# A change to a kernel

A Trainium2 kernel in raw Bass for eight cores. Each change is traced through the code before it is run; then its result is given, and at the end why.

## The inputs

From the reference program:

~~~python
D_MODEL = 1024
BATCH = 8
SEQ = 2048
DEPTH = 1
DEC_BATCH = 128
DEC_SEQ = 8
PAST_LEN = 16384
RET_HEADS = 4
RET_DK = 128
RET_DV = 128
RET_QK_W = RET_HEADS * RET_DK
RET_V_W = RET_HEADS * RET_DV
RET_CHUNK = 128
ROPE_BASE = 10000.0
SSM_W = D_MODEL // 2
SSM_GROUP = 16
SSM_GROUPS = SSM_W // SSM_GROUP
SSM_STATE = 64
DT_MIN = 1e-3
DT_MAX = 1e-1
D_FF = 4 * D_MODEL
N_BRANCH = 2
EPS = 1e-6
IN_SPLITS = (RET_QK_W, 2 * RET_QK_W, 2 * RET_QK_W + RET_V_W, 2 * RET_QK_W + 2 * RET_V_W,
             2 * RET_QK_W + 2 * RET_V_W + SSM_W, 2 * RET_QK_W + 2 * RET_V_W + SSM_W + D_MODEL)
IN_COLS = 2 * RET_QK_W + 2 * RET_V_W + SSM_W + N_BRANCH * D_MODEL
def setup_inputs(seed: int = 0) -> dict:
    key = jax.random.key(seed)
    ks = jax.random.split(key, 28)
    f32 = jnp.float32
    nrm = lambda k, shape, s: jax.random.normal(k, shape, f32) * s
    n_idx = jnp.arange(SSM_STATE, dtype=f32)
    lam_re = -0.5 + nrm(ks[10], (DEPTH, SSM_GROUPS, SSM_STATE), 0.01)
    lam_im = math.pi * n_idx[None, None, :] + nrm(ks[11], (DEPTH, SSM_GROUPS, SSM_STATE), 0.01)
    log_dt = jax.random.uniform(ks[12], (DEPTH, SSM_GROUPS), f32, math.log(DT_MIN), math.log(DT_MAX))
    return {
        'x_prompt': nrm(ks[0], (BATCH, SEQ, D_MODEL), 1.0),
        'x_sample': nrm(ks[1], (DEC_BATCH, DEC_SEQ, D_MODEL), 1.0),
        'c_prompt': nrm(ks[2], (BATCH, D_MODEL), 1.0),
        'c_sample': nrm(ks[3], (DEC_BATCH, D_MODEL), 1.0),
        'state_ret': nrm(ks[4], (DEPTH, DEC_BATCH, RET_HEADS, RET_DK, RET_DV), 1.0),
        'state_ssm_re': nrm(ks[5], (DEPTH, DEC_BATCH, SSM_GROUPS, SSM_STATE), 0.5),
        'state_ssm_im': nrm(ks[6], (DEPTH, DEC_BATCH, SSM_GROUPS, SSM_STATE), 0.5),
        'w_ada': nrm(ks[7], (DEPTH, D_MODEL, 6 * D_MODEL), D_MODEL ** -0.5),
        'b_ada': nrm(ks[8], (DEPTH, 6 * D_MODEL), 0.02),
        'norm1_g': 1.0 + nrm(ks[9], (DEPTH, D_MODEL), 0.02),
        'norm2_g': 1.0 + nrm(ks[13], (DEPTH, D_MODEL), 0.02),
        'w_in': nrm(ks[14], (DEPTH, D_MODEL, IN_COLS), D_MODEL ** -0.5),
        'ssm_lambda_re': lam_re,
        'ssm_lambda_im': lam_im,
        'ssm_log_dt': log_dt,
        'ssm_b_re': nrm(ks[15], (DEPTH, SSM_GROUPS, SSM_STATE, SSM_GROUP), (2 * SSM_GROUP) ** -0.5),
        'ssm_b_im': nrm(ks[16], (DEPTH, SSM_GROUPS, SSM_STATE, SSM_GROUP), (2 * SSM_GROUP) ** -0.5),
        'ssm_c_re': nrm(ks[17], (DEPTH, SSM_GROUPS, SSM_GROUP, SSM_STATE), (2 * SSM_STATE) ** -0.5),
        'ssm_c_im': nrm(ks[18], (DEPTH, SSM_GROUPS, SSM_GROUP, SSM_STATE), (2 * SSM_STATE) ** -0.5),
        'ssm_d': nrm(ks[19], (DEPTH, SSM_GROUPS, SSM_GROUP), 1.0),
        'w_glu': nrm(ks[20], (DEPTH, SSM_W, SSM_W), SSM_W ** -0.5),
        'w_br': nrm(ks[21], (DEPTH, RET_V_W, D_MODEL), RET_V_W ** -0.5),
        'w_bs': nrm(ks[22], (DEPTH, SSM_W, D_MODEL), SSM_W ** -0.5),
        'w_out': nrm(ks[23], (DEPTH, D_MODEL, D_MODEL), D_MODEL ** -0.5),
        'w_up': nrm(ks[24], (DEPTH, D_MODEL, D_FF), D_MODEL ** -0.5),
        'w_down': nrm(ks[25], (DEPTH, D_FF, D_MODEL), D_FF ** -0.5),
        'norm_f_g': 1.0 + nrm(ks[26], (D_MODEL,), 0.02),
    }
~~~

## The kernel

This version passes the check below. Parts that the changes do not touch are left out, as marked.

~~~python
import math
from contextlib import ExitStack
import numpy as np
import concourse.bass as bass
import concourse.mybir as mybir
from concourse.bass_utils import run_bass_kernel_spmd
F32 = mybir.dt.float32
BF16 = mybir.dt.bfloat16
I32 = mybir.dt.int32
AF = mybir.ActivationFunctionType
ALU = mybir.AluOpType
MUL, ADD, SUB = ALU.mult, ALU.add, ALU.subtract
# ... lines 13 to 19 left out
KB = 1024
class Arena:
# ... lines 22 to 25 left out
    def at(self, off):
        self.off = off
    def alloc(self, free_shape, dt):
# ... lines 29 to 33 left out
        assert self.off + nb <= self.cap, ("arena overflow", self.off, nb, self.cap)
# ... lines 35 to 64 left out
    for T in range(NT):
# ... lines 66 to 93 left out
def build_program(cd):
# ... lines 95 to 136 left out
    kdd = dint("kdd", [16, 32, 240], BF16)
    es = ExitStack()
    with es:
# ... lines 140 to 142 left out
        AR = Arena(nc, es, "arena", 211456)
        def bank(b):
            return PS[:, 512 * b:512 * (b + 1)]
        def bankbf(b):
            return PS[:, 512 * b:512 * (b + 1)].bitcast(BF16)
# ... lines 148 to 162 left out
        assert AR.off <= 5 * KB, AR.off
        R_A, R_B, R_C, R_G, R_D, R_S5, WK = 5 * KB, 21 * KB, 37 * KB, 45 * KB, 77 * KB, 81 * KB, 117 * KB
        AR.at(R_A)
        wQK = AR.alloc([8, 1024], BF16)
        AR.at(R_B)
        wVG = AR.alloc([8, 1024], BF16)
        AR.at(R_C)
        wU = AR.alloc([8, 512], BF16)
        AR.at(R_A)
# ... lines 172 to 174 left out
        AR.at(R_G)
        adaA = AR.alloc([8, 2048], BF16)
        AR.at(R_G)
        adaB = [AR.alloc([8, 512], BF16) for _ in range(2)]
        R0b = AR.alloc([16, 4, 128], BF16)
        AR.at(R_G)
        wG = AR.alloc([8, 2048], BF16)
        AR.at(R_D)
        wglu = AR.alloc([4, 512], BF16)
        AR.at(R_D)
        dI = AR.alloc([512], F32)
        AR.at(R_S5)
        Wst = AR.alloc([2, 16, 128], BF16)
# ... lines 188 to 192 left out
        AR.at(R_S5 + 8 * KB)
        Wall = AR.alloc([2, 16, 128], BF16)
        tC = [AR.alloc([16, 32], F32) for _ in range(4)]
        AR.at(WK)
# ... lines 197 to 233 left out
        AR.at(SPEC)
# ... lines 235 to 251 left out
        AR.at(WK)
# ... lines 253 to 256 left out
        tB = [AR.alloc([64], F32) for _ in range(4)]
        PW = AR.alloc([2, 9, 16], F32)
        PWr = AR.alloc([2, 8, 16], F32)
        EB = AR.alloc([2, 16, 16], F32)
        tL_at = AR.off
        tL = [AR.alloc([1024], F32) for _ in range(2)]
        Cl = AR.alloc([2, 16, 8, 16], F32)
        assert AR.off <= SETE, (AR.off, SETE)
        AR.at(tL_at)
        cTf = AR.alloc([136], F32)
        cTt = AR.alloc([136], F32)
        lamr, lami, ldt = s5c[:, 0:16], s5c[:, 16:32], s5c[:, 32:48]
# ... lines 269 to 275 stand in the diff
        htmp = yg.rearrange("p a b -> p (a b)").bitcast(F32)
        AR.at(R_G + 16 * KB)
        gts = [AR.alloc([512], F32) for _ in range(2)]
        gtb = [AR.alloc([512], F32) for _ in range(4)]
        wup_at = [R_C] + [R_S5 + 8 * KB * i for i in range(4)] + [S5W + 8 * KB * i for i in range(3)]
        wup = []
        for a in wup_at:
            AR.at(a)
            wup.append(AR.alloc([4 * D], BF16))
        AR.at(R_A)
        wdnL = AR.alloc([16, D], BF16)
        AR.at(R_G)
# ... lines 288 to 290 left out
        AR.at(WK)
# ... lines 292 to 294 left out
        assert AR.off <= S5W
        AR.at(R_D)
        R0f = [AR.alloc([4, 128], F32) for _ in range(2)]
        AR.at(R_S5 + 32 * KB)
        yo = AR.alloc([D], F32)
        AR.at(SPEC)
# ... lines 301 to 309 left out
        AR.at(S5W + 24 * KB)
# ... lines 311 to 314 left out
        d_s5p = sem("d_s5p")
# ... lines 316 to 321 left out
        m_evA = sem("m_evA")
# ... lines 323 to 329 left out
        t_dve = sem("t_dve")
        t_pool = sem("t_pool")
        t_wst = sem("t_wst")
        t_wstc = sem("t_wstc")
        t_CL = sem("t_CL")
        t_K = sem("t_K")
        t_Kd = sem("t_Kd")
        t_Ka = sem("t_Ka")
        t_tz = sem("t_tz")
        t_Tp = sem("t_Tp")
        d_kd = sem("d_kd")
# ... lines 341 to 357 left out
        r_rt = sem("r_rt")
        r_qr = sem("r_qr")
        r_vb = sem("r_vb")
        r_tg = sem("r_tg")
        r_gs = sem("r_gs")
# ... lines 363 to 439 left out
        d_gt2 = sem("d_gt2")
        f_up = sem("f_up")
        f_rl = sem("f_rl")
        f_hid = sem("f_hid")
        f_dn = sem("f_dn")
        f_dh = sem("f_dh")
        f_ga = sem("f_ga")
        f_x2 = sem("f_x2")
        f_yo = sem("f_yo")
        d_y = sem("d_y")
        d_R0f = d_rot
        g_Vm = sem("g_Vm")
# ... lines 452 to 458 stand in the diff
        S_IT = [7, 9, 12, 14, 16, 18, 20, 22]
        def s_begun(it):
            return S_IT.index(it) if it in S_IT else None
        def s_ended(it):
            return s_begun(it - 2)
        CB = (0, 2, 1, 3)
        def glu_of(it):
            for u, i0 in ((0, 13), (1, 18), (2, 23), (3, 27)):
                if i0 <= it < i0 + 4:
                    return u, it - i0
            return None, 0
        IT_GLUD = 22
# ... lines 471 to 476 left out
        def pe_program(e):
# ... lines 478 to 486 left out
            def front(n, b):
                e.wait_ge(n_xn, n + 1)
                for k in range(8):
                    ins = e.transpose(out=bankbf(b)[:, k * 128:(k + 1) * 128], in_=xn[:, k * 128:(k + 1) * 128], identity=identb)
                ins.then_inc(n_tp, 1)
            def front_1(T):
                if T == 0:
                    e.wait_ge(c_ident, 2)
                if T >= 1:
                    e.wait_ge(n_hT, T)
                if T >= 3:
                    e.wait_ge(r_Pm, T - 2)
                front(T, 5)
            def qk_1(T):
                hT = hT2[T % 2]
                e.wait_ge(n_hT, T + 1)
                e.wait_ge(d_wQK, 16)
# ... lines 504 to 511 stand in the diff
                        e.wait_ge(e_st, 5)
                    for k in range(8):
                        ins = e.matmul(bank(j), lhsT=hT[:, k, :], rhs=wQK[:, k, j * 512:(j + 1) * 512], start=k == 0, stop=k == 7)
                    ins.then_inc(r_z, 1)
            def vg_1(T):
                hT = hT2[T % 2]
                e.wait_ge(d_wVG, 16)
                for j in range(2):
                    if T >= 1:
                        if j == 0:
# ... lines 522 to 530 stand in the diff
                        e.wait_ge(e_gl, 1 + j)
                    for k in range(8):
                        ins = e.matmul(bank(2 + j), lhsT=hT[:, k, :], rhs=wVG[:, k, j * 512:(j + 1) * 512], start=k == 0, stop=k == 7)
                    ins.then_inc(r_z, 1)
            def u_1(T):
                hT = hT2[T % 2]
                e.wait_ge(d_wU, 16)
                if T >= 1:
                    e.wait_ge(r_uT, T)
                for c in range(4):
                    for k in range(8):
                        ins = e.matmul(bank(6)[:, c * 128:(c + 1) * 128], lhsT=wU[:, k, CB[c] * 128:(CB[c] + 1) * 128], rhs=hT[:, k, :], start=k == 0, stop=k == 7)
                ins.then_inc(r_u, 1)
# ... lines 544 to 547 left out
            def qkT_1(T):
# ... lines 549 to 553 left out
                for h in range(4):
                    e.transpose(out=bankbf(4)[:, h * 128:(h + 1) * 128], in_=qr[:, h, :], identity=identb)
                for h in range(4):
                    ins = e.transpose(out=bankbf(4)[:, (4 + h) * 128:(5 + h) * 128], in_=kr[:, h, :], identity=identb)
                ins.then_inc(r_bt, 1)
            def retT_1(T, b):
# ... lines 560 to 564 left out
                for h in range(4):
                    ins = e.transpose(out=bankbf(b)[:, h * 128:(h + 1) * 128], in_=retf[:, h, :], identity=identb)
# ... lines 567 to 573 left out
            def ret_1(T):
# ... lines 575 to 577 left out
                e.wait_ge(r_vb, T + 1)
# ... lines 579 to 617 left out
                    e.wait_ge(m_evB, j)
                e.wait_ge(r_retf, j + 1)
                e.wait_ge(d_adaB[j % 2], 16 * (j // 2 + 1))
                w = adaB[j % 2]
                if j < 4:
                    for k in range(8):
                        ins = e.matmul(bank(7)[0:17, :], lhsT=cTb[:, k, :], rhs=w[:, k, :], start=k == 0, stop=k == 7)
                else:
                    for mi in range(4):
                        for k in range(8):
                            ins = e.matmul(bank(7)[:, mi * 17:(mi + 1) * 17], lhsT=w[:, k, mi * 128:(mi + 1) * 128], rhs=cTb[:, k, :], start=k == 0, stop=k == 7)
                ins.then_inc(m_mmB, 1)
            def tables_wst(part):
# ... lines 631 to 648 stand in the diff
                    gl = g % 16
                    o = bank(b)[0:16, gi * 128:(gi + 1) * 128]
                    e.matmul(o[:, 0:112], lhsT=EB[hs, 0, gl, :], rhs=Cl[hs, 0, gl, 1:8, :].rearrange("p l m -> p (l m)"), start=True, stop=False)
                    e.matmul(o[:, 0:112], lhsT=EB[hs, 1, gl, :], rhs=Cl[hs, 1, gl, 1:8, :].rearrange("p l m -> p (l m)"), start=False, stop=True)
                    e.matmul(o[:, 112:128], lhsT=EB[hs, 0, gl, :], rhs=Cr[hs, gl, :], start=True, stop=False)
                    ins = e.matmul(o[:, 112:128], lhsT=EB[hs, 1, gl, :], rhs=Cni[hs, gl, :], start=False, stop=True)
                ins.then_inc(t_K, 1)
            def state_S5(s, b):
                u, hf = s // 2, s % 2
                e.wait_ge(d_U8[hf], 16 * (u + 1))
                if s == 0:
                    e.wait_ge(t_wstc, 4)
                for part in range(2):
                    for gi in range(8):
                        gl = hf * 8 + gi
                        for gh in range(2):
                            hs = slice(64 * gh, 64 * gh + 64)
                            ins = e.matmul(bank(b + part)[hs, gi * 64:(gi + 1) * 64], lhsT=Wst[:, part, gl, hs], rhs=U8[hf][:, gh, gi, :], start=True, stop=True)
# ... lines 667 to 684 left out
            def state_S5d():
                e.wait_ge(d_U8d, 16)
                e.wait_ge(r_rt, 2 * (PD + 2) + 2)
                for part in range(2):
                    for gl in range(16):
                        for gh in range(2):
                            hs = slice(64 * gh, 64 * gh + 64)
                            c = part * 256 + gl * 16
                            ins = e.matmul(bank(0)[hs, c:c + 16], lhsT=Wst[:, part, gl, hs], rhs=U8d[:, gl // 8 * 16 + gh * 8 + gl % 8, :], start=True, stop=True)
                ins.then_inc(e_D, 1)
            def out_S5d():
                e.wait_ge(e_Sp, 1)
                e.wait_ge(r_vb, PD + 5)
                e.wait_ge(r_gs, PD + 5)
# ... lines 699 to 701 left out
                    for gh, hs in H2:
                        e.matmul(o[gh], lhsT=Toep[:, gh * 16 + gl, :], rhs=U8d[:, gl // 8 * 16 + gh * 8 + gl % 8, :], start=True, stop=False)
                    for gh, hs in H2:
                        e.matmul(o[gh], lhsT=CL[hs, 0, gl, :], rhs=SpD[hs, 0, gl, :], start=False, stop=False)
                    for gh, hs in H2:
                        ins = e.matmul(o[gh], lhsT=CL[hs, 1, gl, :], rhs=SpD[hs, 1, gl, :], start=False, stop=True)
                ins.then_inc(e_y, 1)
            def glu(u, m, b):
                e.wait_ge(d_ssm, 16 * (u + 1))
                e.wait_ge(d_wglu, 16)
                for c in range(4):
                    ins = e.matmul(bank(b), lhsT=wglu[:, CB[c], CB[m] * 128:(CB[m] + 1) * 128], rhs=ssmU[u][:, c, :], start=c == 0, stop=c == 3)
# ... lines 714 to 723 stand in the diff
                    mod_B(T - 2)
                if 13 <= T <= 16:
                    e.wait_ge(r_retf, T - 1)
                    if T >= 14:
                        e.wait_ge(p_tgl, T - 13)
                    glu(0, T - 13, 7)
                vg_1(T)
                if T >= 1:
                    scores_1(T - 1)
                if T >= 2:
                    retT_1(T - 2, 4)
# ... lines 735 to 745 stand in the diff
                    state_S5(s_begun(T), 0)
                if s_ended(T) is not None:
                    e.wait_ge(r_vb, T + 1)
                    e.wait_ge(r_gs, T + 1)
                    out_S5(s_ended(T), 2)
                if T == PD + 1:
                    ret_dec()
                if T == PD + 2:
                    state_S5d()
                if T == PD + 4:
                    out_S5d()
            def gate_r(T):
# ... lines 758 to 760 left out
                for hh in range(2):
                    if T >= 1:
                        e.wait_ge(p_ms, 2 * (T - 1) + 1 + hh)
                    else:
                        e.wait_ge(r_rt, 2 * NT - 1 + hh)
# ... lines 766 to 772 left out
            def gate_s(T):
                hT = hT2[(T + 1) % 2]
                for hh in range(2):
                    if T >= 1:
                        e.wait_ge(p_ts, 2 * (T - 1) + 1 + hh)
                    else:
                        e.wait_ge(r_vb, NT)
                        e.wait_ge(r_gs, NT)
# ... lines 781 to 955 left out
        def act_program(e):
            e.wait_ge(d_s5c, 16)
            e.activation(out=tA[0], in_=ldt, func=AF.Exp).then_inc(t_exp, 1)
            e.wait_ge(t_dve, N_LDT)
# ... lines 960 to 962 left out
            e.wait_ge(t_dve, N_ANG)
# ... lines 964 to 974 left out
            def front_hT(n, b, scale_, shift_, dst):
                e.wait_ge(n_tp, n + 1)
                for k in range(8):
                    ins = e.activation(out=dst[:, k, :], in_=bankbf(b)[:, k * 128:(k + 1) * 128], func=AF.Identity, scale=scale_[:, k, 0:1], bias=shift_[:, k, 0:1])
# ... lines 979 to 986 left out
            def vb_1(T):
# ... lines 988 to 993 left out
                e.copy(out=vbd if T == PD else vb2[T % 2], in_=bank(2)).then_inc(r_vb, 1)
# ... lines 995 to 999 left out
            def qkT_1(T):
# ... lines 1001 to 1006 left out
                e.copy(out=qkT.rearrange("p a b -> p (a b)"), in_=bankbf(4)).then_inc(r_qkT, 1)
            def retT_1(T, b):
# ... lines 1009 to 1011 left out
                e.copy(out=retT2[T % 2].rearrange("p a b -> p (a b)"), in_=bankbf(b)[:, 0:512]).then_inc(r_retT, 1)
            def uT_1(T):
                u, j = unit_of(T)
                e.wait_ge(r_u, T + 1)
                src = bank(6).rearrange("p (c t n) -> p c t n", c=4, t=8)
                if u is None:
                    e.copy(out=uTd.rearrange("p c (t n) -> p c t n", t=8), in_=src).then_inc(r_uT, 1)
                else:
                    if j == 0 and u >= 1:
                        e.wait_ge(d_uw, 16 * u)
                    e.copy(out=uT.rearrange("p c (t n) -> p c t n", t=8)[:, :, :, j * 16:(j + 1) * 16], in_=src).then_inc(r_uT, 1)
# ... lines 1023 to 1032 left out
            def Rb_1(T):
# ... lines 1034 to 1037 left out
                e.copy(out=Rb, in_=Rf).then_inc(r_Rb, 1)
            def Dsb_S5(s, b):
                for part in range(2):
                    e.wait_ge(s_D, 2 * s + 1 + part)
# ... lines 1042 to 1044 left out
                    e.copy(out=Dsb[:, part, :], in_=bank(b + part)).then_inc(s_Dc, 1)
# ... lines 1046 to 1058 left out
                    e.wait_ge(d_h2s, 16 * T)
                else:
                    e.wait_ge(m_A2, 4)
                if T != PD:
                    front_hT(NT + T, b, A2, sh2, h2T)
            def store_hT(T):
                e.wait_ge(n_hT, T + 1)
                e.dma_start(out=hTd[T], in_=hT2[T % 2].rearrange("p a b -> p (a b)")).then_inc(d_hTs[T % 2], 16)
            def store_ret(T):
                e.wait_ge(r_retT, T + 1)
                e.dma_start(out=retd[T], in_=retT2[T % 2].rearrange("p a b -> p (a b)")).then_inc(d_rts[T % 2], 16)
            def store_yg(s):
                u, hf = s // 2, s % 2
                e.wait_ge(s_gl, 2 * s + 2)
                dst = ysd[u].rearrange("(q g) p n -> q p g n", q=2)
                e.dma_start(out=dst[hf], in_=yg.rearrange("p h (g n) -> p (h g) n", g=8)).then_inc(d_yw, 16)
            front_sq(0)
            front_sq(1)
            hT_1(0)
            store_hT(0)
            for T in range(NT):
                if T + 1 < NT and T + 1 != PD:
                    hT_1(T + 1)
                if T >= 1:
                    qkT_1(T - 1)
                if T + 1 < NT:
                    store_hT(T + 1)
                if T + 2 < NT:
                    front_sq(T + 2)
                if 13 <= T <= 16:
                    tgl_2(T - 13, 7)
                vb_1(T)
                tg_1(T)
                if T >= 2:
                    retT_1(T - 2, 4)
                uT_1(T)
                if T >= 2:
                    store_ret(T - 2)
                if T >= 1 and T - 1 != PD:
                    squares_1(T - 1)
# ... lines 1099 to 1123 stand in the diff
                    Dsb_S5(s_begun(T), 0)
                if s_ended(T) is not None:
                    gelu_S5(s_ended(T), 2)
                    store_yg(s_ended(T))
                if T == PD + 1:
                    squares_1(PD)
                if T == PD + 4:
                    e.wait_ge(e_y, 1)
                    e.wait_ge(d_uDw, 16)
                    for gh in range(2):
                        e.activation(out=ygd[:, gh * 256:(gh + 1) * 256], in_=bank(2 + gh)[:, 0:256], func=AF.Gelu_apprx_tanh).then_inc(e_gl, 1)
                if T >= 1 and T - 1 != PD:
                    Rb_1(T - 1)
# ... lines 1137 to 1213 left out
        def dve_program(e):
# ... lines 1215 to 1218 left out
            steps = [0]
            def done(ins):
                ins.then_inc(t_dve, 1)
                steps[0] += 1
                e.wait_ge(t_dve, steps[0])
            def tt_(o, a, b, op):
                done(e.tensor_tensor(out=o, in0=a, in1=b, op=op))
# ... lines 1226 to 1232 left out
            def angle(dst, src, shift):
                ts_(tA[5], src, shift, None, ADD)
# ... lines 1235 to 1238 left out
            def powers():
# ... lines 1240 to 1243 left out
                assert steps[0] == N_LDT, steps
                angle(tA[7], tA[2], 0.0)
                angle(tA[12], tA[2], math.pi / 2.0)
                assert steps[0] == N_ANG, steps
# ... lines 1248 to 1252 left out
                for l0, n in ((1, 1), (2, 2), (4, 4)):
# ... lines 1254 to 1261 left out
                    tt_(o[0], t[0], t[1], SUB)
                    tt_(o[1], t[2], t[3], ADD)
                assert steps[0] == N_PW, steps
                for l in range(8):
                    done(e.tensor_copy(out=PWr[:, :, l, :], in_=PW[:, :, 8 - l, :]))
            def input_factor():
# ... lines 1268 to 1278 left out
                tt_(tA[2], tA[2], tA[5], SUB)
# ... lines 1280 to 1284 left out
                tt_(t[1], Bi, ei, MUL)
                tt_(EB[:, 0], t[0], t[1], SUB)
                tt_(t[0], Br, ei, MUL)
                tt_(t[1], Bi, er, MUL)
                tt_(EB[:, 1], t[0], t[1], ADD)
                ts_(Cni, Ci, -1.0, None, MUL)
                done(e.tensor_copy(out=L8[:, 0, :], in_=PW[:, 0, 8, :]))
                done(e.tensor_copy(out=L8[:, 1, :], in_=PW[:, 1, 8, :]))
                ts_(L8[:, 2, :], PW[:, 1, 8, :], -1.0, None, MUL)
            def prods(hf, tab, wr, wi):
                g = slice(8 * hf, 8 * hf + 8)
                p = [tab[:, c, 0:8, g].rearrange("p l g -> p g l").unsqueeze(3).to_broadcast([128, 8, 8, 16]) for c in range(2)]
# ... lines 1297 to 1314 stand in the diff
                tt_(t[1], w[1], p[1], MUL)
                tt_(Cl[:, 0, 8 * hf:8 * hf + 8].rearrange("p g l m -> p (g l m)"), tL[0], tL[1], SUB)
            def out_weights_im(hf):
                p, w, t = prods(hf, PWr, Cr, Ci)
                tt_(t[0], w[0], p[1], MUL)
                tt_(t[1], w[1], p[0], MUL)
                stt_(Cl[:, 1, 8 * hf:8 * hf + 8].rearrange("p g l m -> p (g l m)"), tL[0], -1.0, tL[1], MUL, SUB)
            def mod_A():
                for blk in range(4):
                    e.wait_ge(m_mmA, blk + 1)
                    ps = bank(blk)[:, 0:68].rearrange("p (k r) -> p k r", k=4)
                    b = cols[:, 4 * blk:4 * blk + 4].unsqueeze(2).to_broadcast([128, 4, 17])
                    if blk < 2:
                        e.tensor_tensor(out=sh1[:, 4 * blk:4 * blk + 4, :], in0=ps, in1=b, op=ADD).then_inc(m_A, 1)
                    else:
                        k = 4 * (blk - 2)
                        e.tensor_tensor(out=A1[:, k:k + 4, :], in0=ps, in1=b, op=ADD).then_inc(m_evA, 1)
                        e.wait_ge(m_evA, blk - 1)
# ... lines 1333 to 1365 left out
            def hT_dec(n, b, tmp, scale_, shift_, dst, seen):
                e.wait_ge(n_tp, n + 1)
                for i in range(2):
                    src = bankbf(b)[:, i * 512:(i + 1) * 512].rearrange("p (k t r) -> p k t r", k=4, t=8)
# ... lines 1370 to 1374 left out
                    e.tensor_tensor(out=t4, in0=src, in1=sc, op=MUL).then_inc(n_tmp, 1)
# ... lines 1376 to 1378 left out
            def rot_1(T):
                e.wait_ge(d_rot[T % 2], 16 * (T // 2 + 1))
                r = rot2[T % 2]
                for j in range(2):
# ... lines 1383 to 1391 left out
                    e.tensor_tensor(out=rt1[:, :, 64:128], in0=src3[:, :, 0:64], in1=r[:, 2 * j + 1], op=MUL).then_inc(r_rt, 1)
# ... lines 1393 to 1398 left out
            def gs_1(T):
                e.wait_ge(r_tg, T + 1)
                e.scalar_tensor_tensor(out=gs2[T % 2], in0=gs2[T % 2], scalar=1.0, in1=bank(3), op0=ADD, op1=MUL).then_inc(r_gs, 1)
            def Rup_1(T):
                i = prompts_before(T)
                e.wait_ge(r_bkv, i + 1)
                src = bank(4).rearrange("p (h d) -> p h d", h=4)
                if i == 0:
                    e.tensor_copy(out=Rf, in_=src).then_inc(r_Rf, 1)
                else:
                    e.wait_ge(r_Rb, i)
                    e.wait_ge(r_Rf, i)
                    for h in range(4):
                        ins = e.scalar_tensor_tensor(out=Rf[:, h, :], in0=Rf[:, h, :], scalar=float(cd[0][h]), in1=src[:, h, :], op0=MUL, op1=ADD)
# ... lines 1413 to 1418 left out
            def retf_1(T):
                e.wait_ge(r_rs4, T + 1)
                e.wait_ge(r_gs, T + 1)
# ... lines 1422 to 1427 left out
            def rot_S5(s):
                hf = s % 2
                for part in range(2):
                    e.wait_ge(s_Dc, 2 * s + 1 + part)
# ... lines 1432 to 1435 left out
                    e.tensor_tensor(out=H[:, part, :], in0=Dsb[:, part, :], in1=glv(cosT, hf), op=MUL).then_inc(s_a, 1)
            def inputs_S5(s):
                u, hf = s // 2, s % 2
                H4 = H.rearrange("p c (g n) -> p c g n", g=8)
                for part, op in ((0, ADD), (1, SUB)):
                    e.wait_ge(s_X, 2 * s + 1 + part)
                    e.wait_ge(s_a, 2 * s + 1 + part)
                    e.tensor_tensor(out=H[:, part, :], in0=H[:, part, :], in1=X[:, part, :], op=op).then_inc(s_b, 1)
# ... lines 1444 to 1457 left out
            def scan_S5(s):
                u, hf = s // 2, s % 2
                for part in range(2):
                    e.wait_ge(s_b, 2 * s + 1 + part)
# ... lines 1462 to 1464 left out
                    e.tensor_tensor_scan(out=Dsb[:, part, :], data0=glv(rpow, hf), data1=H[:, part, :], initial=0.0, op0=MUL, op1=ADD).then_inc(s_Q, 1)
# ... lines 1466 to 1469 left out
            def state_S5(s):
# ... lines 1471 to 1485 left out
                for part, op in ((0, SUB), (1, ADD)):
                    e.tensor_tensor(out=Sprev[:, part, :, 1:64], in0=H4[:, part, :, 0:63], in1=X4[:, part, :, 0:63], op=op).then_inc(s_f, 1)
# ... lines 1488 to 1490 left out
                for part, op in ((0, SUB), (1, ADD)):
                    e.tensor_tensor(out=SL[:, part, g], in0=H4[:, part, :, 63], in1=X4[:, part, :, 63], op=op).then_inc(s_f, 1)
# ... lines 1493 to 1498 left out
                    e.tensor_tensor(out=sd1[:, 1], in0=SD[:, 0], in1=l8[1], op=MUL).then_inc(e_st, 1)
                    e.wait_ge(e_st, 3)
                    e.tensor_tensor(out=sd0, in0=sd0, in1=sd1, op=ADD).then_inc(e_st, 1)
                else:
                    e.wait_ge(e_D, 1)
                    e.wait_ge(e_st, 4)
                    s0 = sd0.rearrange("p c g b -> p (c g b)")
                    e.tensor_tensor(out=s0, in0=s0, in1=bank(0), op=ADD).then_inc(e_st, 1)
            def gate_glu(i, raw, dst):
                e.wait_ge(p_tgl, i + 1)
                e.scalar_tensor_tensor(out=dst, in0=tgl, scalar=1.0, in1=raw, op0=ADD, op1=MUL).then_inc(p_ssmg, 1)
            powers()
# ... lines 1511 to 1523 stand in the diff
                    e.wait_ge(d_hTs[PD % 2], 16 * (PD // 2))
                    e.wait_ge(t_CL, 2)
# ... lines 1526 to 1533 stand in the diff
                    inputs_S5(s_begun(T - 1))
                if 2 <= T <= 9:
                    mod_B(T - 2)
                if T == PD + 2:
                    decode_S5(True)
                if T == PD + 4:
                    e.wait_ge(s_y, 4)
                    e.tensor_copy(out=SpD, in_=SD).then_inc(e_Sp, 1)
                if T + 2 < NT:
                    front_ms(T + 2)
                if T >= 1:
                    Pm_1(T - 1)
                gs_1(T)
                if T + 2 < NT:
                    front_xn(T + 2)
                if s_begun(T - 1) is not None:
                    scan_S5(s_begun(T - 1))
                if 13 <= T <= 16:
                    m = T - 13
                    if m == 0:
                        e.wait_ge(d_ssd, 16)
                        e.wait_ge(d_ssm, 16)
                    gate_glu(m, ssm[:, m, :], ssmg[0][:, m, :])
# ... lines 1557 to 1574 stand in the diff
                    decode_S5(False)
                if T >= 1:
                    retf_1(T - 1)
                if s_begun(T) is not None:
                    rot_S5(s_begun(T))
                if s_begun(T - 1) is not None:
                    unrot_S5(s_begun(T - 1))
            def battn_2(T):
                e.wait_ge(p_out, T + 1)
                if T >= 1:
                    e.wait_ge(p_x1, T)
                    e.wait_ge(n_sq, NT + T)
                e.wait_ge(d_gt1, 16 if T < PD else 144)
# ... lines 1588 to 1717 left out
        def pool_program(e):
# ... lines 1719 to 1723 left out
            steps = [0]
            def done(ins):
                ins.then_inc(t_pool, 1)
                steps[0] += 1
                e.wait_ge(t_pool, steps[0])
            def tt_(o, a, b, op):
                done(e.tensor_tensor(out=o, in0=a, in1=b, op=op))
            def rot_table(k):
# ... lines 1732 to 1737 left out
                tt_(cw, a[0], a[1], SUB)
# ... lines 1739 to 1746 left out
                tt_(cosT[:, :, k:2 * k], a[0], a[1], SUB)
# ... lines 1748 to 1755 left out
            cast_load(e, wU, w_in, d_wU, 2048, 2560)
            e.wait_ge(c_ident, 1)
            front_rs(0)
            e.wait_ge(t_dve, N_PW)
            e.wait_ge(t_exp, 6)
            done(e.memset(cosT[:, :, 0:1], 1.0))
            done(e.memset(sinT[:, :, 0:1], 0.0))
            tt_(cosT[:, :, 1], PW[:, 0, 8, :], tA[13], MUL)
            tt_(sinT[:, :, 1], PW[:, 1, 8, :], tA[13], MUL)
            def load_adaB(j):
                c0 = (2048, 2560, 5120, 5632, 3072, 3584, 4096, 4608)[j]
                if j >= 2:
# ... lines 1768 to 1773 stand in the diff
            front_rs(1)
            rot_table(16)
            def rot_1(T):
                for j in range(2):
                    dst = qr2[T % 2] if j == 0 else krd if T == PD else kr2[T % 2]
                    e.wait_ge(r_rt, 2 * T + 1 + j)
                    if T >= 2:
                        e.wait_ge(r_bt, T - 1)
                        if j == 1:
                            e.wait_ge(r_bkv, prompts_before(T - 1))
                    e.tensor_tensor(out=dst, in0=rt0[j], in1=rt1, op=ADD).then_inc(r_qr, 1)
            def rs4_1(T):
# ... lines 1786 to 1791 left out
            def sin_S5(s):
                for part in range(2):
                    e.wait_ge(s_Dc, 2 * s + 2 - part)
                    if s >= 1:
                        e.wait_ge(s_f, 5 * s)
                    e.tensor_tensor(out=X[:, part, :], in0=Dsb[:, 1 - part, :], in1=glv(sinT, s % 2), op=MUL).then_inc(s_X, 1)
            def unsin_S5(s):
                e.wait_ge(s_b, 2 * s + 2)
                e.wait_ge(s_Q, 2 * s + 2)
                for part in range(2):
                    e.tensor_tensor(out=X[:, part, :], in0=Dsb[:, 1 - part, :], in1=glv(sinT, s % 2), op=MUL).then_inc(s_Y, 1)
            for T in range(NT):
# ... lines 1804 to 1812 left out
                if T == 1:
                    done(e.memset(rpow[:, :, 0:1], 0.0))
                    done(e.tensor_copy(out=rpow[:, :, 1:64], in_=tA[4].unsqueeze(2).to_broadcast([128, 16, 63])))
                    assert steps[0] == N_POOL, steps
                if 2 <= T <= 7:
                    load_adaB(T)
                if T == 7:
                    e.wait_ge(t_Kd, 8)
# ... lines 1821 to 1890 left out
        def sp_program(e):
# ... lines 1892 to 1902 left out
            def load_rot(T):
                if T >= 2:
                    e.wait_ge(r_rt, 2 * (T - 1))
                e.dma_start(out=rot2[T % 2].rearrange("p a h d -> p (a h d)"), in_=k_rot[T]).then_inc(d_rot[T % 2], 16)
            def load_mask(i):
                e.dma_start(out=mask.rearrange("p h i -> p (h i)"), in_=k_mask[i]).then_inc(d_mask, 16)
            load_x(0)
            load_x(1)
            load_rot(0)
            e.wait_ge(t_tz, 1)
            zero = Toep[0:16].rearrange("p g c -> p (g c)")[:, 0:32 * 112].rearrange("p (g c) -> p g c", g=32)
            e.dma_start(out=kdd[:, :, 128:240], in_=zero).then_inc(d_kd, 16)
            e.wait_ge(m_mmA, 4)
            for j, c0 in enumerate((2048, 2560, 5120, 5632)):
                e.dma_start(out=gtb[j][0:17], in_=b_row[:, c0:c0 + 512].partition_broadcast(17)).then_inc(d_gtb, 16)
            e.dma_start(out=dI[0:16], in_=dskip).then_inc(d_s5p, 16)
# ... lines 1919 to 1924 stand in the diff
            def store_uT(u):
                e.wait_ge(r_uT, (4, 8, 13, 17)[u])
                e.dma_start(out=uTd_[u].rearrange("(c g) q n -> (c g q n)", c=4).rearrange("(c p x) -> p c x", c=4, p=128), in_=uT).then_inc(d_uw, 16)
            def load_U8(s):
                u, hf = s // 2, s % 2
                e.wait_ge(d_uw, 16 * (u + 1))
# ... lines 1931 to 1937 stand in the diff
                e.wait_ge(d_yw, 32 * (u + 1))
                if u in (1, 2):
                    e.wait_ge(p_ssmg, n_glu(u - 1, 3) + 1)
                    e.wait_ge(p_glu, n_glu(u - 1, 3) + 1)
                elif u == 3:
# ... lines 1943 to 1955 stand in the diff
                e.wait_ge(r_uT, PD + 1)
                e.dma_start(out=uDd.rearrange("g q n -> (g q n)").rearrange("(c p x) -> p c x", c=4, p=128), in_=uTd).then_inc(d_uDw, 16)
                e.wait_ge(d_uDw, 16)
                e.dma_start(out=U8d, in_=uDd.rearrange("g p n -> p g n")).then_inc(d_U8d, 16)
            def store_gt(j):
                if j < 2:
                    e.wait_ge(m_A2, j + 1)
                else:
                    e.wait_ge(m_evB, j + 1)
                e.dma_start(out=gtd[j // 2][:, (j % 2) * 512:(j % 2) * 512 + 512], in_=gts[j % 2][0:17]).then_inc(d_gts[j % 2], 16)
            def load_hT(T):
                n = NT + T
# ... lines 1968 to 1974 left out
            def load_ret(T):
# ... lines 1976 to 1978 left out
                else:
                    e.wait_ge(r_rt, 2 * NT - 2)
# ... lines 1981 to 1987 left out
                e.dma_start(out=h2d[T], in_=h2T.rearrange("p a b -> p (a b)")).then_inc(d_h2s, 16)
            for T in range(NT):
                if T == 16:
                    load_hT(0)
                if T == 0:
                    e.wait_ge(d_wU, 16)
                if T + 3 < NT + 2:
                    load_x(T + 3)
                if T == 16:
                    load_ret(0)
                    load_ret(1)
                if T + 2 < NT:
# ... lines 2000 to 2008 stand in the diff
                        load_U8(s)
                if T == PD + 1:
                    e.wait_ge(t_Tp, 4)
                    e.dma_start(out=SD.rearrange("p c g b -> p (c g b)"), in_=sssm).then_inc(d_SD, 16)
                if T == PD + 1:
                    decode_u()
                if T == PD:
                    e.wait_ge(r_Pm, PD)
                    load_mask(1)
                if T == PD + 1:
                    e.wait_ge(r_Pm, PD + 1)
                    load_mask(0)
# ... lines 2021 to 2037 left out
            e.wait_ge(r_rt, 2 * NT)
# ... lines 2039 to 2224 left out
~~~

## The check

Each version is built for the chip and then run in the instruction-level simulator with its race detector on. The run must end, and the outputs must be finite and agree with the reference within bounds. A version can fail by a data race, a semaphore race, a deadlock, NaN or inf, wrong values, a read of memory that it has not written, or a refusal by the build. The simulator fills memory that was never written with NaN and refuses most reads of bytes that still belong to an earlier tile. The race detector takes semaphore waits and drains, with what follows from them, as order. Queue order serves between TensorE's matmuls and transposes, except in the row-tile case below; on another engine it does not order a compute instruction's write after an earlier compute instruction's read, whatever the distance. It also counts as data races, when nothing orders them, two engines on one PSUM bank and 32-partition quadrant, reads included; two matmuls from different row tiles of one tiling mode into one bank and quadrant; and two Pool instructions in which different Q7 cores both read or both write the same 16 partitions, the cores being counted from each operand's start partition. A wait on an engine's compute instruction covers its earlier compute instructions. Most reads of SBUF or PSUM bytes last written under another tensor's name are refused, padding included.

## Change 1, to the kernel above

~~~diff
--- before.py
+++ after.py
@@ -269,7 +269,7 @@
         Br, Bi, Cr, Ci = [s5c[:, 48 + 256 * i:48 + 256 * (i + 1)].rearrange("p (g m) -> p g m", g=16) for i in range(4)]
         AR.at(tB_at)
         Cni = AR.alloc([16, 16], F32)
-        AR.at(R_S5 + 8 * KB)
+        AR.at(R_G)
         Kb = AR.alloc([32, 128], BF16)
         AR.at(WK + 4 * KB)
         Ttmp = AR.alloc([32, 128], BF16)
@@ -452,7 +452,8 @@
         g_kv = sem("g_kv")
         g_Rn = sem("g_Rn")
         d_Rn = [sem("d_Rn%d" % i) for i in range(2)]
-        N_LDT, N_ANG, N_PW, N_WALL, N_CL = 2, 12, 34, 77, 89
+        N_LDT, N_ANG, N_PW, N_CL0, N_CL, N_WALL = 2, 12, 34, 71, 77, 89
+        K_ORDER = (0, 1, 4, 5, 2, 3, 6, 7)
         N_POOL = 4 + 5 * 11 + 2
         def cast_load(e, dst3, src2, s, c0=0, c1=None):
             e.dma_start(out=dst3, in_=src2.rearrange("(k p) c -> p k c", p=128)[:, :, c0:c1], max_dma_last_dim=10240).then_inc(s, 16)
@@ -504,8 +505,8 @@
                 for j in range(2):
                     if T >= 1:
                         e.wait_ge(r_rt, 2 * (T - 1) + 1 + j)
-                    if T in (2, 3):
-                        e.wait_ge(t_wstc, 2 * (T - 2) + 1 + j)
+                    if T in (3, 4):
+                        e.wait_ge(t_wstc, 2 * (T - 3) + 1 + j)
                     if s_begun(T - 1) is not None:
                         e.wait_ge(s_Dc, 2 * s_begun(T - 1) + 1 + j)
                     if T == PD + 3 and j == 0:
@@ -522,9 +523,9 @@
                             e.wait_ge(r_vb, T)
                         else:
                             e.wait_ge(r_gs, T)
-                    if 3 <= T <= 6:
-                        e.wait_ge(t_Kd, 2 * (T - 3) + 1 + j)
-                        e.wait_ge(t_Ka, 2 * (T - 3) + 1 + j)
+                    if T == 0:
+                        e.wait_ge(t_Kd, 7 + j)
+                        e.wait_ge(t_Ka, 7 + j)
                     if s_ended(T - 1) is not None:
                         e.wait_ge(s_gl, 2 * s_ended(T - 1) + 1 + j)
                     if T == PD + 5:
@@ -631,18 +632,19 @@
                 e.wait_ge(t_dve, N_WALL)
                 e.wait_ge(c_ident, 2)
                 for gq in range(2):
-                    e.wait_ge(r_rt, 2 * (part + 2) - 1 + gq)
+                    e.wait_ge(r_rt, 2 * (part + 3) - 1 + gq)
                     for gi in range(8):
                         ins = e.transpose(out=bankbf(gq)[:, gi * 128:(gi + 1) * 128], in_=Wall[:, part, gq * 8 + gi, :], identity=identb)
                     ins.then_inc(t_wst, 1)
-            def tables_K(kq):
-                T = kq // 2 + 2
-                b = 2 + kq % 2
-                e.wait_ge(t_dve, N_WALL + 6 if kq < 2 else N_CL)
-                if kq % 2 == 0:
-                    e.wait_ge(r_vb, T + 1)
-                else:
-                    e.wait_ge(r_gs, T + 1)
+            def tables_K(i):
+                kq = K_ORDER[i]
+                b = 2 + i % 2
+                e.wait_ge(t_dve, N_CL0 if i < 4 else N_CL)
+                if i < 2:
+                    e.wait_ge(m_evA, 2)
+                else:
+                    e.wait_ge(t_Kd, i - 1)
+                    e.wait_ge(t_Ka, i - 1)
                 for gi in range(4):
                     g = kq * 4 + gi
                     hs = slice(64 * (g // 16), 64 * (g // 16) + 64)
@@ -714,10 +716,15 @@
                 ins.then_inc(p_glu, 1)
             front_1(0)
             mod_A()
+            for i in range(4):
+                tables_K(i)
             for T in range(NT):
                 if T + 1 < NT:
                     front_1(T + 1)
                 qk_1(T)
+                if T == 0:
+                    for i in range(4, 8):
+                        tables_K(i)
                 if T >= 1:
                     qkT_1(T - 1)
                 if 2 <= T <= 9:
@@ -735,11 +742,8 @@
                 u_1(T)
                 if T >= 1:
                     ret_1(T - 1)
-                if T in (1, 2):
-                    tables_wst(T - 1)
-                if 2 <= T <= 5:
-                    tables_K(2 * T - 4)
-                    tables_K(2 * T - 3)
+                if T in (2, 3):
+                    tables_wst(T - 2)
                 if s_begun(T) is not None:
                     for j in range(2):
                         e.wait_ge(r_rt, 2 * T + 1 + j)
@@ -1099,25 +1103,20 @@
                 if T == PD + 1:
                     e.wait_ge(r_oT, 1)
                     e.copy(out=oTs, in_=bank(7)).then_inc(r_oTs, 1)
-                if T in (1, 2):
+                if T in (2, 3):
                     for gq in range(2):
-                        i = 2 * (T - 1) + gq
+                        i = 2 * (T - 2) + gq
                         e.wait_ge(t_wst, i + 1)
-                        e.copy(out=Wst[:, T - 1, gq * 8:(gq + 1) * 8, :].rearrange("p g q -> p (g q)"), in_=bankbf(gq)).then_inc(t_wstc, 1)
-                if 2 <= T <= 5:
-                    for kq in (2 * T - 4, 2 * T - 3):
-                        e.wait_ge(t_Kd, kq + 1)
-                        src = bank(2 + kq % 2)[0:16, :].rearrange("p (g c) -> p g c", g=4)
-                        e.copy(out=Kb[0:16, kq * 4:(kq + 1) * 4, 0:112], in_=src[:, :, 0:112]).then_inc(t_Ka, 1)
+                        e.copy(out=Wst[:, T - 2, gq * 8:(gq + 1) * 8, :].rearrange("p g q -> p (g q)"), in_=bankbf(gq)).then_inc(t_wstc, 1)
                 if T == 4:
                     e.wait_ge(t_dve, N_CL)
                     e.wait_ge(t_pool, N_POOL)
                     e.wait_ge(t_wst, 4)
                     for part in range(2):
                         e.copy(out=CL[:, part].rearrange("p g (m l) -> p g m l", l=8), in_=Cl[:, part].rearrange("p g l m -> p g m l")).then_inc(t_CL, 1)
-                if T in (7, 8):
+                if T in (5, 6):
                     e.wait_ge(d_toep, 128)
-                    for i in (0, 1) if T == 7 else (2, 3):
+                    for i in (0, 1) if T == 5 else (2, 3):
                         g = slice(8 * i, 8 * i + 8)
                         e.copy(out=Toep[:, g, :].rearrange("p g (m l) -> p g m l", l=8), in_=Ttmp[:, g, :].rearrange("p g (l m) -> p g m l", l=8)).then_inc(t_Tp, 1)
                 if s_begun(T) is not None:
@@ -1297,18 +1296,22 @@
                 w = [a[:, g, :].unsqueeze(2).to_broadcast([128, 8, 8, 16]) for a in (wr, wi)]
                 t = [x.rearrange("p (g l m) -> p g l m", g=8, l=8) for x in tL]
                 return p, w, t
-            def state_weights(hf):
+            def state_weights(hf, part):
                 g = slice(8 * hf, 8 * hf + 8)
                 p = [PW[:, c, 0:8, g].rearrange("p l g -> p g l").unsqueeze(2).to_broadcast([128, 8, 16, 8]) for c in range(2)]
                 w = [EB[:, c, g, :].unsqueeze(3).to_broadcast([128, 8, 16, 8]) for c in range(2)]
                 t = [x.rearrange("p (g m l) -> p g m l", g=8, m=16) for x in tL]
-                o = [Wall[:, c, 8 * hf:8 * hf + 8, :].rearrange("p g x -> p (g x)") for c in range(2)]
-                tt_(t[0], w[0], p[0], MUL)
-                tt_(t[1], w[1], p[1], MUL)
-                tt_(o[0], tL[0], tL[1], SUB)
-                tt_(t[0], w[0], p[1], MUL)
-                tt_(t[1], w[1], p[0], MUL)
-                tt_(o[1], tL[0], tL[1], ADD)
+                tt_(t[0], w[0], p[part], MUL)
+                tt_(t[1], w[1], p[1 - part], MUL)
+                tt_(Wall[:, part, g, :].rearrange("p g x -> p (g x)"), tL[0], tL[1], (SUB, ADD)[part])
+            def K_dve(i):
+                kq = K_ORDER[i]
+                if i == 0:
+                    e.wait_ge(d_s5p, 32)
+                e.wait_ge(t_K, i + 1)
+                src = bank(2 + i % 2)[0:16, :].rearrange("p (g c) -> p g c", g=4)
+                dd = dI[0:16, kq * 64:(kq + 1) * 64].rearrange("p (g m) -> p g m", g=4)
+                e.tensor_tensor(out=Kb[0:16, kq * 4:(kq + 1) * 4, 112:128], in0=src[:, :, 112:128], in1=dd, op=ADD).then_inc(t_Kd, 1)
             def out_weights_re(hf):
                 p, w, t = prods(hf, PWr, Cr, Ci)
                 tt_(t[0], w[0], p[0], MUL)
@@ -1511,13 +1514,19 @@
             front_ms(0)
             front_xn(0)
             input_factor()
-            e.wait_ge(d_kd, 16)
-            state_weights(0)
             front_ms(1)
             mod_A()
             front_xn(1)
-            state_weights(1)
-            assert steps[0] == N_WALL, steps
+            out_weights_re(0)
+            out_weights_im(0)
+            assert steps[0] == N_CL0, steps
+            out_weights_re(1)
+            K_dve(0)
+            K_dve(1)
+            out_weights_im(1)
+            assert steps[0] == N_CL, steps
+            K_dve(2)
+            K_dve(3)
             for T in range(NT):
                 if T + 1 == PD:
                     e.wait_ge(r_u, PD - 1)
@@ -1526,8 +1535,14 @@
                     hT_dec(PD, 5, htmp, A1, sh1, hT2[PD % 2], 0)
                 rot_1(T)
                 if T == 0:
-                    out_weights_re(0)
-                    out_weights_im(0)
+                    e.wait_ge(d_kd, 16)
+                    state_weights(0, 0)
+                    K_dve(4)
+                    K_dve(5)
+                    state_weights(0, 1)
+                    K_dve(6)
+                    K_dve(7)
+                    state_weights(1, 0)
                 if s_ended(T) is not None:
                     state_S5(s_ended(T))
                 if s_begun(T - 1) is not None:
@@ -1557,18 +1572,8 @@
                 if T >= 1 and T - 1 != PD:
                     Rup_1(T - 1)
                 if T == 1:
-                    out_weights_re(1)
-                if T == 2:
-                    out_weights_im(1)
-                    assert steps[0] == N_CL, steps
-                if 2 <= T <= 5:
-                    e.wait_ge(d_s5p, 32)
-                    e.wait_ge(t_wst, 4)
-                    for kq in (2 * T - 4, 2 * T - 3):
-                        e.wait_ge(t_K, kq + 1)
-                        src = bank(2 + kq % 2)[0:16, :].rearrange("p (g c) -> p g c", g=4)
-                        dd = dI[0:16, kq * 64:(kq + 1) * 64].rearrange("p (g m) -> p g m", g=4)
-                        e.tensor_tensor(out=Kb[0:16, kq * 4:(kq + 1) * 4, 112:128], in0=src[:, :, 112:128], in1=dd, op=ADD).then_inc(t_Kd, 1)
+                    state_weights(1, 1)
+                    assert steps[0] == N_WALL, steps
                 if T >= 1:
                     ms4_1(T - 1)
                 if T == PD + 2:
@@ -1768,6 +1773,7 @@
                     e.wait_ge(m_mmB, j - 1)
                 else:
                     e.wait_ge(m_mmA, 4)
+                    e.wait_ge(d_kd, 32)
                 cast_load(e, adaB[j % 2], w_ada, d_adaB[j % 2], c0, c0 + 512)
             for k in (2, 4, 8):
                 rot_table(k)
@@ -1919,6 +1925,9 @@
             e.dma_start(out=seqp, in_=k_seqp).then_inc(d_s5p, 16)
             e.wait_ge(d_wQK, 16)
             load_x(2)
+            e.wait_ge(t_Kd, 8)
+            e.wait_ge(t_Ka, 8)
+            e.dma_start(out=kdd[:, :, 0:128], in_=Kb[0:16]).then_inc(d_kd, 16)
             e.wait_ge(d_wVG, 16)
             load_rot(1)
             load_mask(0)
@@ -1931,7 +1940,7 @@
                 if u >= 1:
                     e.wait_ge(s_y, 2 * (s - 2) + 2)
                 else:
-                    e.wait_ge(t_dve, N_CL)
+                    e.wait_ge(t_dve, N_WALL)
                 src = uTd_[u].rearrange("(q g) p n -> q p g n", q=2)
                 e.dma_start(out=U8[hf].rearrange("p h g n -> p (h g) n"), in_=src[hf]).then_inc(d_U8[hf], 16)
             def load_ssm(u):
@@ -1943,13 +1952,10 @@
                     e.wait_ge(d_uw, 64)
                 src = ysd[u].rearrange("(c g) q n -> (c g q n)", c=4).rearrange("(c p x) -> p c x", c=4, p=128)
                 e.dma_start(out=ssmU[u], in_=src).then_inc(d_ssm, 16)
-            def tables():
-                e.wait_ge(t_Kd, 8)
-                e.wait_ge(t_Ka, 8)
-                e.dma_start(out=kdd[:, :, 0:128], in_=Kb[0:16]).then_inc(d_kd, 16)
             def load_toep():
                 e.wait_ge(d_kd, 32)
                 e.wait_ge(t_pool, N_POOL)
+                e.wait_ge(t_dve, N_WALL)
                 for a in range(8):
                     e.dma_start(out=Ttmp[a:128:8], in_=kdd[:, :, (7 - a) * 16:(7 - a) * 16 + 128]).then_inc(d_toep, 16)
             def decode_u():
@@ -2000,9 +2006,7 @@
                     load_rot(T + 2)
                 if 2 <= T <= 5:
                     store_gt(T - 2)
-                if T == 5:
-                    tables()
-                if T == 6:
+                if T == 3:
                     load_toep()
                 for s, t in ((0, 5), (1, 5), (2, 10), (3, 12), (4, 15)):
                     if T == t:
~~~

### Trace

1. The diff hunk by hunk.
 - Layout: `Kb` ([32,128] BF16, 8 KiB) moves from `R_S5 + 8 * KB` to `R_G`.
 - Constants: `N_CL0, N_CL, N_WALL` = 71, 77, 89, and a new `K_ORDER`.
 - `qk_1`: the `t_wstc` waits move from T 2, 3 to T 3, 4 (banks 0, 1).
 - `vg_1`: the waits on `t_Kd` and `t_Ka` move to T = 0, values 7 and 8 (banks 2, 3).
 - `tables_wst`: a step later on `r_rt`. `tables_K(i)`: new index, new waits on `t_dve`, `m_evA`, `t_Kd`, `t_Ka`.
 - PE body: `tables_K(0..3)` before the loop, 4..7 after `qk_1(0)`; the old calls go; `tables_wst` at T 2, 3.
 - ScalarE loop: `Wst` copies at T 2, 3; the block copying `Kb[..., 0:112]` is removed; `Toep` copies at T 5, 6.
 - VectorE: `state_weights(hf, part)`, new `K_dve(i)`, new order before and inside the loop, old K block removed.
 - Pool: `load_adaB` gains `d_kd` 32 in its else branch.
 - SP: the `kdd[:, :, 0:128]` store moves before the loop; `tables()` goes; `load_U8` and `load_toep` waits change; `load_toep` at T = 3.

2. Step counts on VectorE. Formerly 77 steps closed after two `state_weights` of 6 each, so 65 stand before them. Now `out_weights_re(0)` and `out_weights_im(0)` add 6: 65 + 6 = 71 = `N_CL0`. `out_weights_re(1)` and `out_weights_im(1)` add 6: 77 = `N_CL`. Four `state_weights` calls of 3 give 89 = `N_WALL`. `K_dve` uses `.then_inc(t_Kd, 1)` and not `done`, so it does not shift the count. The asserts hold.

3. Algebra of `state_weights`. Part 0: w0*p[0], w1*p[1], SUB. Part 1: w0*p[1], w1*p[0], ADD. These are the two former halves, so the values stay.

4. Does `Kb` at `R_G` meet live bytes? `adaA` (32 KiB) starts there. PE runs `mod_A()` and then `tables_K(0)`, whose last matmul increments `t_K`; `K_dve(0)` waits `t_K` 1 before it writes `Kb`. A wait on a compute instruction covers the engine's earlier compute instructions, so the reads of `adaA` are over. `adaB[0]` lands on the same bytes, and its load now waits `d_kd` 32, which only follows the `Kb` store. `gtb` and `gts` begin 16 KiB higher. No clash shows.

5. Banks 2 and 3 for the first `tables_K`. VectorE's `mod_A` reads banks 0 to 3. For blk 2 and 3 it increments `m_evA`, and `tables_K(0)` and `(1)` wait `m_evA` 2. The wait on `N_CL0` comes later still on VectorE. The banks are free when PE writes.

6. Does `out_weights` for half 1 overwrite what PE reads for i 0 to 3? `K_ORDER` gives kq 0, 1, 4, 5, so g is 0..7 and 16..23, and `gl = g % 16` is 0..7. `out_weights_*(1)` writes `Cl[:, :, 8:16]`. The halves are disjoint. For i 4 to 7, gl is 8..15, behind the `N_CL` wait.

7. The waits of `tables_K(i)` by hand.
 - i = 0: `t_dve` 71, `m_evA` 2; writes bank 2; `t_K` = 1.
 - i = 1: the same waits; bank 3; `t_K` = 2.
 - i = 2: `e.wait_ge(t_Kd, 1)` and `e.wait_ge(t_Ka, 1)`; bank 2.
 Is each met? `t_Kd`: `K_dve(0)` waits `d_s5p` 32 and `t_K` 1, then increments it to 1. The `d_s5p` loads of `dI` and `seqp` stand on SP before its new `t_Kd` and `t_Ka` waits, so they do not depend on K. `t_Kd` reaches 1, then 2.

8. Who increments `t_Ka`? In the version before, the ScalarE line `e.copy(out=Kb[0:16, kq * 4:(kq + 1) * 4, 0:112], in_=src[:, :, 0:112]).then_inc(t_Ka, 1)` ran for T 2..5, two per trip: 8 increments. That matches exactly the greatest waits of the old code, `2 * (T - 3) + 1 + j` = 8 at T = 6 and `e.wait_ge(t_Ka, 8)` in `tables()`.
 The diff deletes that block. Is it re-entered somewhere? The only ScalarE hunk adds lines for `Wst` and for the `Toep` trip numbers. `K_dve` increments `t_Kd` alone. No added line in any hunk increments `t_Ka`.

9. Could a line left out raise `t_Ka`? Such lines are the same in both versions. An additional increment there would have let the old waits pass before the copies were done, since 8 increments already met the need of 8. The complete set of changed lines is in the diff, and it contains no replacement for the copy.

10. Following this on the machine. PE holds at `tables_K(2)` on `t_Ka >= 1` with `t_Ka` = 0. VectorE does `K_dve(0)`, `K_dve(1)`, `out_weights_im(1)`, and then `K_dve(2)` waits `t_K` 3, which PE never raises. SP holds at its new `e.wait_ge(t_Ka, 8)`. ScalarE can finish `hT_1(0)`, but `vb_1(0)` needs bank 2 from `vg_1(0)`, which stands behind PE's hold. Nothing can end PE's hold, on any schedule. The Trainium skill's page on debugging hangs names an unsatisfiable semaphore wait as a cause of such a stop.

11. The other consequence: columns 0:112 of `Kb` have no writer, so the `kdd` store would read unwritten bytes or those of `adaA`. That store stands behind `t_Ka` 8 and is never issued, so it cannot be met first.

12. Remaining places, briefly. `tables_wst(0)` at T = 2 waits `r_rt` 5 and 6, which `rot_1(2)` gives; `qk_1(3)` waits `t_wstc` 1 and 2, in step. `load_toep` at T = 3 waits `N_WALL`, reached at T = 1. All of these lie after the stop.

13. Weighing. The asserts hold, and the accesses made before the stop are ordered by `t_K`, `m_evA` and `t_dve`. The lost increment of `t_Ka` is certain and is met at the third K block, before the main loop starts. The forecast is that PE, VectorE and SP wait for ever.

Verdict before the run: it deadlocks (chance of passing: 3 in 100).

### Result

The version deadlocked.

~~~text
DeadlockException: Deadlock detected!
simulate(): machine quiescent with 5 timeline(s) still parked — deadlock:
  Core 0: PE is stuck at I-224 (EventSemaphore, just before kernel.py:653): t_Ka (Sem127) is 0 and must be >= 1. Nothing found on this core adds to it.
  Core 0: ACT is stuck at I-13525 (EventSemaphore, just before kernel.py:982): n_tp (Sem138) is 1 and must be >= 2. PE I-269 (Matmult, kernel.py:491) would add 1, but comes 45 instructions after I-224, where PE is stuck; 32 more instructions would add to it.
  Core 0: PL is stuck at I-17921 (EventSemaphore, just before kernel.py:1790): r_rt (Sem151) is 0 and must be >= 1. DVE I-15474 (TensorTensor, kernel.py:1395) would add 1, but comes 8 instructions after I-15466, where DVE is stuck; 33 more instructions would add to it.
  Core 0: DVE is stuck at I-15466 (EventSemaphore, just before kernel.py:1314): t_K (Sem125) is 2 and must be >= 3. PE I-240 (Matmult, kernel.py:656) would add 1, but comes 16 instructions after I-224, where PE is stuck; 5 more instructions would add to it.
  Core 0: SP is stuck at I-18460 (EventSemaphore, just before kernel.py:1930): t_Kd (Sem126) is 2 and must be >= 8. DVE I-15467 (TensorTensor, kernel.py:1314) would add 1, but comes 1 instruction after I-15466, where DVE is stuck; 5 more instructions would add to it.
~~~

## Trying a fix

Steps 8 and 10 found this. PE's message, `t_Ka` is 0 and must be >= 1, is the wait of `tables_K(2)`; DVE's `t_K` 2 of 3 and SP's `t_Kd` 2 of 8 stand behind it. The eight ScalarE copies, each after its `K_dve` read, must return in the new block order.

~~~diff
--- before.py
+++ after.py
@@ -1077,8 +1077,15 @@
                 dst = ysd[u].rearrange("(q g) p n -> q p g n", q=2)
                 e.dma_start(out=dst[hf], in_=yg.rearrange("p h (g n) -> p (h g) n", g=8)).then_inc(d_yw, 16)
+            def K_act(i):
+                kq = K_ORDER[i]
+                e.wait_ge(t_Kd, i + 1)
+                src = bank(2 + i % 2)[0:16, :].rearrange("p (g c) -> p g c", g=4)
+                e.copy(out=Kb[0:16, kq * 4:(kq + 1) * 4, 0:112], in_=src[:, :, 0:112]).then_inc(t_Ka, 1)
             front_sq(0)
             front_sq(1)
             hT_1(0)
             store_hT(0)
+            for i in range(4):
+                K_act(i)
             for T in range(NT):
                 if T + 1 < NT and T + 1 != PD:
@@ -1088,4 +1095,7 @@
                 if T + 1 < NT:
                     store_hT(T + 1)
+                if T == 0:
+                    for i in range(4, 8):
+                        K_act(i)
                 if T + 2 < NT:
                     front_sq(T + 2)
~~~

`K_act` gives `t_Ka` its 8 increments and writes columns 0:112 of `Kb`. Its wait on `t_Kd` keeps ScalarE and VectorE apart in the bank. The first four copies precede `hT_1(1)`, and the last four precede `vb_1(0)`, whose bank waits for them. The risk is a fault hidden until now: the earlier `load_toep` no longer follows the `CL` copies, and the left-out addresses of `Ttmp` and `Cl` decide whether that matters. They likely lie apart. Chance of passing: 82 in 100.

The patched version passed the check.

The pass confirms that the missing copies and their increments were the fault. The patch cures it and keeps the earlier K blocks; it gives up none of the change. No run tested either group of calls alone, and the patched version was not run on a chip. The forecast guesses at left-out lines for `Cl`, but calls `Ttmp`'s address left out too: `AR.at(WK + 4 * KB)` stands in the diff. The pass shows no clash there.

## Why change 1 failed

The rule comes from the code and the message: a wait with no increment left never ends. Before the change, ScalarE's copies in trips 2 to 5 gave every count of `t_Ka` that `vg_1` and `tables()` waited for. The increment has to come with the copy that fills columns 0:112, not alone. A chip would hang too; the Trainium skill's page on debugging hangs names an unsatisfiable semaphore wait as a cause.

The trace in hindsight. The forecast was right, by the right cause. Step 8 decided it, and step 10 followed it to the stop.

Step 10 is false where it lets ScalarE run on to `vb_1(0)`. ScalarE parks earlier, at `n_tp` 1 of 2: `hT_1(T + 1)` comes before `vb_1(T)` in the loop, and `front_1(1)` stands behind PE's hold. Step 10 is also false where it says that SP holds at `e.wait_ge(t_Ka, 8)`: the wait on `t_Kd` 8 stands just before it, and SP parks there, at 2.

Steps 2 and 9 rest partly on left-out lines; the message settles step 9's doubt, since nothing on the core adds to `t_Ka`. Step 11's unwritten columns 0:112 were never reached; the patched version writes them in `K_act`.

To carry over. When a change moves a block that several engines share to an earlier place, list each engine's part in the deleted lines, and find its work and its increment again in the added lines, or show that nothing still needs them.
